# Fourier phase: evacuation of the short and left units redistributed between the scalar and vector engines, with the left_short sums moved to another PSUM bank

A Trainium2 kernel in raw Bass, reviewed for correctness before it was run.

## The reference

~~~python
import math
import jax, jax.numpy as jnp
from jax import lax
import numpy as np
D_MODEL = 1024
BATCH = 1
SEQ = 512
DEPTH = 1
DEC_BATCH = 1
DEC_SEQ = 2048
PAST_LEN = 128
MIX_WIDTH = D_MODEL
FOURIER_WIDTH = D_MODEL // 2
N_FOURIER_GROUPS = 4
FOURIER_GROUP = FOURIER_WIDTH // N_FOURIER_GROUPS
HEAD_DIM = 64
N_HEADS = (MIX_WIDTH - FOURIER_WIDTH) // HEAD_DIM
N_KV_HEADS = 2
Q_PER_KV = N_HEADS // N_KV_HEADS
ATTN_WIDTH = N_HEADS * HEAD_DIM
KV_WIDTH = N_KV_HEADS * HEAD_DIM
IN_WIDTH = FOURIER_WIDTH + ATTN_WIDTH + 2 * KV_WIDTH
WINDOW = 128
BLOCK = 128
D_FF = 4 * D_MODEL
LN_EPS = 1e-5
DEEPNORM_ALPHA = (2.0 * DEPTH) ** 0.25
DEEPNORM_BETA = (8.0 * DEPTH) ** -0.25
NEG_BIG = -1e30
kernel_name = 'hymba_fnet_swa_alibi_deepnorm_encoder'
def layer_norm(x, g, b):
    xf = x.astype(jnp.float32)
    mu = jnp.mean(xf, axis=-1, keepdims=True)
    var = jnp.mean(jnp.square(xf - mu), axis=-1, keepdims=True)
    y = (xf - mu) * lax.rsqrt(var + LN_EPS) * g.astype(jnp.float32) + b.astype(jnp.float32)
    return y.astype(x.dtype)
def alibi_slopes():
    h = jnp.arange(N_HEADS, dtype=jnp.float32)
    return jnp.exp2(-8.0 * (h + 1.0) / N_HEADS)
def fourier_mix(u, w_fourier):
    B, S, _ = u.shape
    ug = u.reshape(B, S, N_FOURIER_GROUPS, FOURIER_GROUP).astype(jnp.float32)
    f = jnp.real(jnp.fft.fft2(ug, axes=(1, 3), norm='ortho')).astype(u.dtype)
    out = jnp.einsum('bsgc,gcd->bsgd', f, w_fourier)
    return out.reshape(B, S, FOURIER_WIDTH)
def windowed_attention(q, k, v, sink_logits):
    B, S, _ = q.shape
    nb = S // BLOCK
    qb = q.reshape(B, nb, BLOCK, N_KV_HEADS, Q_PER_KV, HEAD_DIM)
    def band(t):
        t = t.reshape(B, S, N_KV_HEADS, HEAD_DIM)
        tp = jnp.pad(t, ((0, 0), (WINDOW, WINDOW), (0, 0), (0, 0)))
        tp = tp.reshape(B, nb + 2, BLOCK, N_KV_HEADS, HEAD_DIM)
        return jnp.concatenate([tp[:, :-2], tp[:, 1:-1], tp[:, 2:]], axis=2)
    kb = band(k)
    vb = band(v)
    scale = 1.0 / math.sqrt(HEAD_DIM)
    scores = jnp.einsum('bnqkgd,bnskd->bnkgqs', qb, kb,
                        preferred_element_type=jnp.float32) * scale
    qi = jnp.arange(BLOCK)
    si = jnp.arange(3 * BLOCK)
    rel = si[None, :] - WINDOW - qi[:, None]
    dist = jnp.abs(rel).astype(jnp.float32)
    key_pos = jnp.arange(nb)[:, None] * BLOCK + si[None, :] - WINDOW
    valid = (jnp.abs(rel) <= WINDOW)[None, :, :] & ((key_pos >= 0) & (key_pos < S))[:, None, :]
    slopes = alibi_slopes().reshape(N_KV_HEADS, Q_PER_KV)
    scores = scores - slopes[:, :, None, None] * dist
    scores = jnp.where(valid[None, :, None, None], scores, NEG_BIG)
    sink = sink_logits.astype(jnp.float32).reshape(N_KV_HEADS, Q_PER_KV)[None, None, :, :, None, None]
    m = jnp.maximum(jnp.max(scores, axis=-1, keepdims=True), sink)
    p = jnp.exp(scores - m)
    denom = jnp.sum(p, axis=-1, keepdims=True) + jnp.exp(sink - m)
    probs = (p / denom).astype(v.dtype)
    out = jnp.einsum('bnkgqs,bnskd->bnqkgd', probs, vb)
    return out.reshape(B, S, ATTN_WIDTH)
def encoder_layer(x, w_in, w_fourier, sink_logits, w_out, ln_mix_g, ln_mix_b,
                  w_ff1, w_ff2, ln_ffn_g, ln_ffn_b):
    proj = x @ w_in
    c1 = FOURIER_WIDTH
    c2 = c1 + ATTN_WIDTH
    c3 = c2 + KV_WIDTH
    u = proj[..., :c1]
    q = proj[..., c1:c2]
    k = proj[..., c2:c3]
    v = proj[..., c3:]
    heads = jnp.concatenate([fourier_mix(u, w_fourier),
                             windowed_attention(q, k, v, sink_logits)], axis=-1)
    x = layer_norm(DEEPNORM_ALPHA * x + heads @ w_out, ln_mix_g, ln_mix_b)
    h = jnp.square(jax.nn.relu(x @ w_ff1))
    x = layer_norm(DEEPNORM_ALPHA * x + h @ w_ff2, ln_ffn_g, ln_ffn_b)
    return x
def trunk(x, ln_emb_g, ln_emb_b, w_in, w_fourier, sink_logits, w_out, ln_mix_g, ln_mix_b,
          w_ff1, w_ff2, ln_ffn_g, ln_ffn_b):
    x = layer_norm(x, ln_emb_g, ln_emb_b)
    for l in range(DEPTH):
        x = encoder_layer(x, w_in[l], w_fourier[l], sink_logits[l], w_out[l],
                          ln_mix_g[l], ln_mix_b[l], w_ff1[l], w_ff2[l],
                          ln_ffn_g[l], ln_ffn_b[l])
    return x
def setup_inputs(seed: int = 0) -> dict:
    key = jax.random.key(seed)
    ks = jax.random.split(key, 16)
    f32 = jnp.float32
    nrm = lambda k, shape, s: jax.random.normal(k, shape, f32) * s
    return {
        'x_prompt': nrm(ks[0], (BATCH, SEQ, D_MODEL), 1.0),
        'x_sample': nrm(ks[1], (DEC_BATCH, DEC_SEQ, D_MODEL), 1.0),
        'ln_emb_g': 1.0 + nrm(ks[2], (D_MODEL,), 0.02),
        'ln_emb_b': nrm(ks[3], (D_MODEL,), 0.02),
        'w_in': nrm(ks[4], (DEPTH, D_MODEL, IN_WIDTH), D_MODEL ** -0.5),
        'w_fourier': nrm(ks[5], (DEPTH, N_FOURIER_GROUPS, FOURIER_GROUP, FOURIER_GROUP), FOURIER_GROUP ** -0.5),
        'sink_logits': nrm(ks[6], (DEPTH, N_HEADS), 0.5),
        'w_out': nrm(ks[7], (DEPTH, MIX_WIDTH, D_MODEL), DEEPNORM_BETA * MIX_WIDTH ** -0.5),
        'ln_mix_g': 1.0 + nrm(ks[8], (DEPTH, D_MODEL), 0.02),
        'ln_mix_b': nrm(ks[9], (DEPTH, D_MODEL), 0.02),
        'w_ff1': nrm(ks[10], (DEPTH, D_MODEL, D_FF), D_MODEL ** -0.5),
        'w_ff2': nrm(ks[11], (DEPTH, D_FF, D_MODEL), DEEPNORM_BETA * D_FF ** -0.5),
        'ln_ffn_g': 1.0 + nrm(ks[12], (DEPTH, D_MODEL), 0.02),
        'ln_ffn_b': nrm(ks[13], (DEPTH, D_MODEL), 0.02),
    }
def reference(x_prompt, x_sample, ln_emb_g, ln_emb_b, w_in, w_fourier, sink_logits, w_out,
              ln_mix_g, ln_mix_b, w_ff1, w_ff2, ln_ffn_g, ln_ffn_b):
    y_prompt = trunk(x_prompt, ln_emb_g, ln_emb_b, w_in, w_fourier, sink_logits, w_out,
                     ln_mix_g, ln_mix_b, w_ff1, w_ff2, ln_ffn_g, ln_ffn_b)
    y_sample = trunk(x_sample, ln_emb_g, ln_emb_b, w_in, w_fourier, sink_logits, w_out,
                     ln_mix_g, ln_mix_b, w_ff1, w_ff2, ln_ffn_g, ln_ffn_b)
    return (y_prompt, y_sample)
_drawn_inputs = setup_inputs
def setup_inputs(seed=0):
    import zlib
    import numpy as np
    out = dict(_drawn_inputs(seed))
    spreads = {}
    factors = {'ln_emb_b': 2.796,
     'sink_logits': 8.0,
     'ln_mix_g': 7.653,
     'ln_mix_b': 7.287,
     'ln_ffn_g': 8.284,
     'ln_ffn_b': 7.924}
    for name, (base, spread) in spreads.items():
        noise = np.random.default_rng([zlib.crc32(name.encode()), seed]).standard_normal(out[name].shape)
        drawn = base * np.exp(spread * noise) if base else spread * noise
        out[name] = __import__('jax').numpy.asarray(drawn.astype(out[name].dtype))
    for name, factor in factors.items():
        out[name] = (out[name] * factor).astype(out[name].dtype)
    return out
~~~

## The kernel before

This version passed the check below.

Parts that the change does not touch are left out, as marked.

~~~python
import itertools
import math
from contextlib import ExitStack
import numpy as np
import concourse.bass as bass
from concourse import mybir
F32 = mybir.dt.float32
F32R = mybir.dt.float32r
ACT = mybir.ActivationFunctionType
ALU = mybir.AluOpType
P = 128
D = 1024
KT = D // P
SEQS = ((0, 512), (512, 2048))
TOK = sum(s for _, s in SEQS)
GRP = 512
NG = TOK // GRP
TPG = GRP // P
NT = TOK // P
FOUR = 512
NFG = 4
FOURIER_HALF = P // 2
HD = 64
NH = 8
NKV = 2
QPK = NH // NKV
IN_W = FOUR + NH * HD + 2 * NKV * HD
KROW = NH * HD
VROW = KROW + NKV * HD
FROW = VROW + NKV * HD
UNITS = IN_W // P
FF = 4 * D
EPS = 1e-5
ALPHA = 2.0 ** 0.25
QSCALE = -1.0 / math.sqrt(HD)
BIG = 1e30
UP_GROUPS = ((0, 512), (1024, 384), (1792, 384))
UP_ORDER = (("P1", "A11", "B11"), ("P6", "S2", "T2"), ("P2", "A12", "B21"), ("P5", "S1", "T1"), ("P7", "S3", "T3"),
            ("P4", "A22", "T4"), ("P3", "S4", "B22"))
DOWN_ORDER = (("P1", "A11", "B11"), ("P6", "S2", "T2"), ("P2", "A12", "B21"), ("P7", "S3", "T3"), ("P5", "S1", "T1"),
              ("P4", "A22", "T4"), ("P3", "S4", "B22"))
H_ORDER = ("A11", "A12", "A22", "S1", "S2", "S3", "S4")
T_ORDER = ("T1", "T3", "T4", "T2")
X_SLOT = {b: j for j, (_, _, b) in enumerate(UP_ORDER)}
def first_pair(g):
    return sum(half // P for _, half in UP_GROUPS[:g])
def pair_of(q):
    g = max(g for g in range(len(UP_GROUPS)) if first_pair(g) <= q)
    return g, q - first_pair(g)
def split_mm(tensor, out, w_hi, w_lo, m_hi, m_lo, first, last, again=False):
    tensor.matmul(out, w_lo, m_hi, start=first, stop=False, skip_group_check=again)
    tensor.matmul(out, w_hi, m_lo, start=False, stop=False, skip_group_check=again)
# ... lines 53 to 56 left out
class Phase:
# ... lines 58 to 64 left out
    def sb(self, name, shape, dt=F32):
        return self.ctx.enter_context(self.nc.sbuf_tensor(f"{self.phase}_{name}", shape, dt))
    def ps(self, name, shape):
        return self.ctx.enter_context(self.nc.psum_tensor(f"{self.phase}_{name}", shape, F32))
    def sem(self, name):
        self.used.append(self.nc.alloc_semaphore(f"{self.phase}_{name}"))
# ... lines 71 to 73 left out
def embed_project(nc, held, x, ln_g, ln_b, w_in, ident, ident_d, xn_d, proj_d, w2_d, t_d, w1_d, ws_d, k_raw, place, load_mixing,
                  load_short_unit, load_sine_unit, load_table, stage_st, short_parts):
    FC = 3 * P
    REST = IN_W - FC
    with ExitStack() as ctx:
# ... lines 79 to 100 left out
        WR = len(w_rest)
# ... lines 102 to 116 left out
        PLAIN = FROW - FC
# ... lines 118 to 126 left out
        def _(sp):
# ... lines 128 to 157 left out
            def store_up(p):
                sp.wait_ge(quad_done, 4 * (NG - 1) + p + 1)
                to = ws_d[p * P:(p + 1) * P, :].rearrange("p (l h c) -> p l h c", l=2, h=2)
                for h in range(2):
                    sp.dma_start(to[:, :, 1 - h, :], quad[:, p, 2 * h:2 * h + 2, :]).then_inc(t_st[p], 16)
            def body(g, more, first=False):
                for j in range(TPG):
# ... lines 165 to 238 left out
        def _(dve):
# ... lines 240 to 341 left out
            for i, (raw, hi, lo) in enumerate(first_tables):
# ... lines 343 to 349 left out
                if i == 1:
                    dve.wait_ge(u_short_ld, 48)
                    fold_short(dve, u_short, half_fold, ends, bias).then_inc(short_folded, 1)
            dve.wait_ge(u_sine_ld, 64)
            fold_sine(dve, u_sine, half_fold, sine_folds)
# ... lines 355 to 395 left out
        def _(pe):
            pe.sem_inc(turned, KT)
            pe.wait_ge(ident_in, 16)
            def body(g, first):
# ... lines 400 to 415 left out
                for i, m in enumerate(order(first)):
# ... lines 417 to 419 left out
                    for k in range(KT):
# ... lines 421 to 424 left out
                        if i == 0:
                            pe.wait_ge(xt_done, g * KT + k + 1)
                        cols = slice(m * P, (m + 1) * P)
                        mm = split_mm(pe, out, w_hi[:, k, cols], w_lo[:, k, cols], xt_hi[:, k, :],
                                      xt_lo[:, k, :], k == 0, k == KT - 1)
# ... lines 430 to 433 left out
def half_sums(u, n, op):
    q, half = n // 4, n // 2
    return [(u[..., 1:q + 1], u[..., n - 1:n - 1 - q:-1], op),
            (u[..., half - 1:half - 1 - q:-1], u[..., half + 1:half + 1 + q], op)]
def end_terms(dve, ends, bias, e, u, size):
    count = u.shape[1] if len(u.shape) == 3 else 1
    first, middle = (u[:, :, at] if len(u.shape) == 3 else u[:, at:at + 1] for at in (0, size // 2))
    dve.tensor_tensor(ends[:, e:e + count, 0], first, middle, ALU.add)
    dve.tensor_tensor(ends[:, e:e + count, 1], first, middle, ALU.subtract)
    dve.drain()
    dve.tensor_scalar(bias[:, e:e + count, :], ends[:, e:e + count, :], 1.0 / math.sqrt(size), None, ALU.mult)
def fold_short(dve, u_short, half_fold, ends, bias):
    size = SEQS[0][1]
    halves = half_fold.rearrange("p h (i s) -> p h i s", i=4)
    parts = ((slice(0, 2), ALU.subtract), (slice(2, 4), ALU.add))
    for tiles, op in parts:
        for h, (a, b, _) in enumerate(half_sums(u_short[:, tiles, :], size, op)):
            dve.tensor_tensor(halves[:, h, tiles, :], a, b, op)
    end_terms(dve, ends, bias, 0, u_short[:, 2:4, :], size)
    dve.drain()
    to = u_short.rearrange("p i t -> p (i t)")[:, 0:1024].rearrange("p (k i s) -> p k i s", k=2, i=4)
    for kind in range(2):
        for tiles, op in parts:
            op = op if kind == 0 else {ALU.add: ALU.subtract, ALU.subtract: ALU.add}[op]
            last = dve.tensor_tensor(to[:, kind, tiles, :], halves[:, 0, tiles, :], halves[:, 1, tiles, :], op)
    return last
def fold_sine(dve, u, half_fold, to):
    q = SEQS[1][1] // 4
    low, high = u
# ... lines 463 to 466 left out
    for kind in range(2):
        dve.tensor_tensor(to[:, kind, :], half_fold[:, 0, :], half_fold[:, 1, :], ALU.add if kind else ALU.subtract)
def fourier(nc, held, proj_d, mixing, ident, u_short, sine_folds, short_table, tables, raw_tables, t_ld, folding, heads_d, stage_st,
            out_st, load_keys_values, load_queries):
    SHORT, LONG = (size for _, size in SEQS)
    ODD, HALF = 512, LONG // 8
    COUNT, WIDE, STEP = even_columns(LONG)
    EVEN = COUNT * STEP
    _, WIDE0, EVEN0 = even_columns(SHORT)
    ODD0 = SHORT // 4
    W, W0 = 2 * (EVEN + ODD), 2 * (EVEN0 + ODD0)
    COS_AT = (0, EVEN + ODD)
    SIN_AT = (EVEN + 2 * ODD, EVEN)
    COS0_AT = (0, EVEN0 + ODD0)
    SIN0_AT = (EVEN0 + 2 * ODD0, EVEN0)
    units = ["short", "sine0", "sine1", "left_short", "left", "cosine0", "cosine1"]
    N = len(units)
    LEFT_ROW = (HD, 0, HD + 32, 32)
    BY_ACT, BY_DVE = range(0, 5), (0, 5, 6)
    ENDS = {0: 0, 3: 2, 4: 3, 5: 4, 6: 5}
    with ExitStack() as ctx:
        al = Phase(nc, ctx, "b", held)
        chan, wf, in_ld = mixing
        half_fold, ends, bias = folding
        t_last = al.sb("t_last", [P, 2, 2, W], F32R)
        tables = [*tables, *((t_last[:, i, 0, :], t_last[:, i, 1, :]) for i in range(2))]
        z_hi = al.sb("z_hi", [P, 2, 2, 512], F32R)
        z_lo = al.sb("z_lo", [P, 2, 2, 512], F32R)
        u_a, u_b = al.sb("u_a", [P, LONG]), al.sb("u_b", [P, LONG])
        u_left = al.sb("u_left", [P, LONG + SHORT])
        y_short = al.sb("y_short", [P, NFG, EVEN0 + ODD0])
        y_long = al.sb("y_long", [P, NFG, EVEN + ODD])
        mix = al.sb("mix", [P, NFG, 2, P])
        heads_more = [al.sb(f"heads{i}", [P, LONG]) for i in range(2)]
        bank = al.ps("bank", [P, 8, 512])
        u_cos0, u_flat = u_short, u_short.rearrange("p i t -> p (i t)")
        place = [u_flat, None, u_b[:], u_left[:, LONG:], u_left[:, 0:LONG], u_flat, u_a[:]]
        out = [heads_more[0][:], u_b[:], u_left[:, 0:LONG], heads_more[0][:], heads_more[1][:]]
        t_hi_done, t_split = al.sem("t_hi_done"), al.sem("t_split")
        left_zero, fold_done = al.sem("left_zero"), al.sem("fold_done")
        u_ld = [None, *al.sems("u_ld", N - 1)]
        U_LD = {"sine0": 32, "sine1": 32, "left_short": 64, "left": 64, "cosine0": 16, "cosine1": 16}
        turned, z_hi_done, z_split = al.sem("turned"), al.sem("z_hi_done"), al.sem("z_split")
        mix_made, mix_done = al.sem("mix_made"), al.sem("mix_done")
        summed, y_act, y_dve, y_zero = al.sem("summed"), al.sem("y_act"), al.sem("y_dve"), al.sem("y_zero")
        mixed_short, short_act, short_dve = al.sem("mixed_short"), al.sem("short_act"), al.sem("short_dve")
        mixed_long, long_act, long_dve = al.sem("mixed_long"), al.sem("long_act"), al.sem("long_dve")
# ... lines 514 to 516 left out
        def folds(n):
            if n == 1:
                return sine_folds
            return place[n][:, 0:2 * (ODD0 if units[n] == "left_short" else 512)].rearrange("p (k s) -> p k s", k=2)
        def is_short(n):
            return units[n] in ("short", "left_short")
        def y_read(n, part):
            return ([(y_act, 2 * n + part + 1)] if n in BY_ACT else []) + (
                [(y_dve, 2 * BY_DVE.index(n) + part + 1)] if n in BY_DVE else [])
        def mix_bank(i):
            return 2 + 3 * (1 - i % 2)
        @block.sync
        def _(sp):
            tok0, size = SEQS[1]
            tok, tok_short = slice(tok0, tok0 + size), slice(SEQS[0][0], SEQS[0][0] + SHORT)
            def rows(at, count, cols):
                return proj_d[FROW + at:FROW + at + count, cols]
            def load_sines(i, u, loaded):
                for half in range(2):
                    sp.dma_start(u[half * HD:(half + 1) * HD, :], rows(FOUR // 2 + i * P + (1 - half) * HD, HD, tok)
                                 ).then_inc(loaded, 16)
            def load_left(cols, at, loaded):
                for g in range(NFG):
                    slot = 0 if g < 2 else 32
                    sp.dma_start(u_left[LEFT_ROW[g]:LEFT_ROW[g] + 1, at:at + cols.stop - cols.start],
                                 rows(FOUR // 2 + g * HD + slot, 1, cols)).then_inc(loaded, 16)
            for slot in range(4):
                sp.wait_ge(stage_st[slot], stores(slot) - 32)
# ... lines 545 to 555 left out
            load_keys_values(sp)
            sp.wait_ge(short_act, NFG)
            sp.wait_ge(short_dve, NFG)
            sp.dma_start(heads_d[0:FOUR, tok_short].rearrange("(g c) t -> c g t", c=P),
                         out[0].rearrange("p (g t) -> p g t", t=SHORT)).then_inc(out_st[0], 16)
            for g in range(NFG):
                sp.wait_ge(long_act, 2 * g + 2)
                sp.wait_ge(long_dve, 2 * g + 2)
# ... lines 564 to 567 left out
        def _(pool):
            pool.memset(u_left[:], 0.0).then_inc(left_zero, 1)
            pool.memset(y_short[:, :, WIDE0:EVEN0], 0.0).then_inc(y_zero, 1)
            for slot in range(4):
                pool.wait_ge(stage_st[slot], stores(slot))
# ... lines 573 to 576 left out
        def _(dve):
            def fold(n):
# ... lines 579 to 585 left out
                if cosine:
                    end_terms(dve, ends, bias, ENDS[n], u, size)
                dve.drain()
                for kind in range(2):
# ... lines 590 to 592 left out
                hi, lo = tables[2 + i]
                dve.wait_ge(t_hi_done, i + 1)
                dve.tensor_tensor(lo, raw_tables[i], hi.bitcast(F32), ALU.subtract).then_inc(t_split, 1)
            def z_low(n):
                w = folds(n).shape[2]
                for kind in range(2):
                    dve.wait_ge(z_hi_done, 2 * n + kind + 1)
                    dve.tensor_tensor(z_lo[:, n % 2, kind, 0:w], bank[:, kind, 0:w], z_hi[:, n % 2, kind, 0:w].bitcast(F32),
                                      ALU.subtract).then_inc(z_split, 1)
            def take_cosines_short():
                for part in range(2):
                    dve.wait_ge(summed, part + 1)
                    if part == 0:
                        dve.wait_ge(y_zero, 1)
                    for i in range(2):
                        for half in range(2):
                            lanes = slice(half * HD, (half + 1) * HD)
                            src, to = (bank[lanes, 4, i * ODD0:(i + 1) * ODD0], y_short[lanes, 2 * i + half, EVEN0:]
                                       ) if part else (bank[lanes, 6, i * WIDE0:(i + 1) * WIDE0],
                                                       y_short[lanes, 2 * i + half, 0:WIDE0])
                            last = dve.tensor_scalar(to, src, bias[lanes, i, part:part + 1], None, ALU.add)
                    last.then_inc(y_dve, 1)
            def take_cosines(n):
                i = n - 5
                for part in range(2):
                    dve.wait_ge(summed, 2 * n + part + 1)
                    for half in range(2):
                        lanes = slice(half * HD, (half + 1) * HD)
                        y = y_long[lanes, 2 * i + half, :]
                        src, to = (bank[lanes, 4, 0:ODD], y[:, EVEN:]) if part else (
                            bank[lanes, 2:4, 0:WIDE], y[:, 0:EVEN].rearrange("p (c w) -> p c w", w=STEP)[:, :, 0:WIDE])
                        last = dve.tensor_scalar(to, src, bias[lanes, ENDS[n], part:part + 1], None, ALU.add)
                    last.then_inc(y_dve, 1)
            def mirrored_short():
                for g in range(NFG):
                    i, o = 2 * g + 1, g * SHORT
                    dve.wait_ge(mixed_short, i + 1)
                    src = bank[:, 5 + i % 3, :]
                    dve.tensor_copy(out[0][:, o + SHORT - 2:o + SHORT // 2:-2], src[:, 1:ODD0])
                    dve.tensor_copy(out[0][:, o + SHORT - 1:o + SHORT // 2:-2], src[:, EVEN0:EVEN0 + ODD0]
                                    ).then_inc(short_dve, 1)
            def mirrored_long(g):
                i, to = 2 * g + 1, out[1 + g]
                b = mix_bank(i)
                dve.wait_ge(mixed_long, 2 * i + 1)
                if g == 2:
                    dve.wait_ge(out_st[0], 16)
                dve.tensor_copy(to[:, LONG - 2:LONG - 2 * WIDE:-2], bank[:, b, 1:WIDE])
                dve.tensor_copy(to[:, LONG - 2 * WIDE:LONG // 2:-2], bank[:, b + 1, 0:LONG // 4 - WIDE]
                                ).then_inc(long_dve, 1)
                dve.wait_ge(mixed_long, 2 * i + 2)
                dve.tensor_copy(to[:, LONG - 1:LONG // 2:-2], bank[:, b + 2, 0:ODD]).then_inc(long_dve, 1)
            z_low(0)
            table_low(0)
            z_low(1)
            table_low(1)
            take_cosines_short()
            fold(2)
            for n in range(2, N - 1):
                fold(n + 1)
                z_low(n)
            z_low(N - 1)
            take_cosines(5)
            mirrored_short()
            take_cosines(6)
            for g in range(NFG):
                mirrored_long(g)
        @block.scalar
        def _(act):
            def table_high(i):
                act.wait_ge(t_ld[i], 16)
                act.copy(tables[2 + i][0], raw_tables[i]).then_inc(t_hi_done, 1)
            def z_high(n):
                w = folds(n).shape[2]
                if n >= 2:
                    act.wait_ge(summed, 2 * (n - 1))
                for kind in range(2):
                    act.wait_ge(turned, 2 * n + kind + 1)
                    act.copy(z_hi[:, n % 2, kind, 0:w], bank[:, kind, 0:w]).then_inc(z_hi_done, 1)
            def copy_mix():
                for slot in range(4):
                    act.wait_ge(stage_st[slot], stores(slot))
                for i in range(2):
                    act.wait_ge(mix_made, i + 1)
                    act.copy(mix[:, 2 * i:2 * i + 2, :, :].rearrange("p g m d -> p (g m d)"), bank[:, 5 + i, :]
                             ).then_inc(mix_done, 1)
            def take_sines_short():
                for part in range(2):
                    act.wait_ge(summed, part + 1)
                    for half in range(2):
                        lanes = slice(half * HD, (half + 1) * HD)
                        y = y_short[lanes, 1 - half::2, :]
                        src, to = (bank[lanes, 7, 0:2 * ODD0], y[:, :, EVEN0:]) if part else (
                            bank[lanes, 5, 0:2 * WIDE0], y[:, :, 0:WIDE0])
                        last = act.copy(to, src.rearrange("p (i s) -> p i s", i=2))
                    last.then_inc(y_act, 1)
            def take_sines(n):
                for part in range(2):
                    act.wait_ge(summed, 2 * n + part + 1)
                    for half in range(2):
                        lanes = slice(half * HD, (half + 1) * HD)
                        y = y_long[lanes, 2 * (n - 1) + 1 - half, :]
                        src, to = (bank[lanes, 4, 0:ODD], y[:, EVEN:]) if part else (
                            bank[lanes, 2:4, 0:WIDE], y[:, 0:EVEN].rearrange("p (c w) -> p c w", w=STEP)[:, :, 0:WIDE])
                        last = act.copy(to, src)
                    last.then_inc(y_act, 1)
            def take_left(n):
                act.wait_ge(y_act, 2 * n)
                for part in range(2):
                    act.wait_ge(summed, 2 * n + part + 1)
                    for g in range(NFG):
                        lane = slice(LEFT_ROW[g], LEFT_ROW[g] + 1)
                        if n == 3:
                            src, to = (bank[lane, 4, 0:ODD0], y_short[lane, g, EVEN0:]) if part else (
                                bank[lane, 2, 0:WIDE0], y_short[lane, g, 0:WIDE0])
                        else:
                            y = y_long[lane, g, :]
                            src, to = (bank[lane, 4, 0:ODD], y[:, EVEN:]) if part else (
                                bank[lane, 2:4, 0:WIDE], y[:, 0:EVEN].rearrange("p (c w) -> p c w", w=STEP)[:, :, 0:WIDE])
                        last = act.activation(to, src, ACT.Identity, bias=bias[lane, ENDS[n], part:part + 1], scale=1.0)
                    last.then_inc(y_act, 1)
            def straight_short():
                for g in range(NFG):
                    i, o = 2 * g, g * SHORT
                    act.wait_ge(mixed_short, i + 1)
                    src = bank[:, 5 + i % 3, :]
                    act.copy(out[0][:, o:o + SHORT // 2 + 1:2], src[:, 0:ODD0 + 1])
                    act.copy(out[0][:, o + 1:o + SHORT // 2:2], src[:, EVEN0:EVEN0 + ODD0]).then_inc(short_act, 1)
            def straight_long(g):
                i, to = 2 * g, out[1 + g]
                b = mix_bank(i)
                act.wait_ge(mixed_long, 2 * i + 1)
                if g == 2:
                    act.wait_ge(out_st[0], 16)
                act.copy(to[:, 0:2 * WIDE - 1:2], bank[:, b, 0:WIDE])
                act.copy(to[:, 2 * WIDE:LONG // 2 + 1:2], bank[:, b + 1, 0:LONG // 4 + 1 - WIDE]).then_inc(long_act, 1)
                act.wait_ge(mixed_long, 2 * i + 2)
                act.copy(to[:, 1:LONG // 2:2], bank[:, b + 2, 0:ODD]).then_inc(long_act, 1)
            z_high(0)
            table_high(0)
            z_high(1)
            table_high(1)
            take_sines_short()
            z_high(2)
            take_sines(1)
            z_high(3)
            take_sines(2)
            copy_mix()
            z_high(4)
            take_left(3)
            z_high(5)
            take_left(4)
            z_high(6)
            straight_short()
            for g in range(NFG):
                straight_long(g)
        @block.tensor
        def _(pe):
            def turn(n):
                if n:
                    pe.wait_ge(z_split, 2 * n)
                count = folds(n).shape[2] // P
                for kind in range(2):
                    if n > 1:
                        pe.wait_ge(fold_done, 2 * (n - 2) + kind + 1)
                    for i in range(count):
                        mm = pe.transpose(bank[:, kind, i * P:(i + 1) * P], folds(n)[:, kind, i * P:(i + 1) * P], ident[:])
                    mm.then_inc(turned, 1)
            def sums(n, part):
                if n > 1 or n and part:
                    for sem, count in y_read(n - 1, part):
                        pe.wait_ge(sem, count)
                pe.wait_ge(z_split, 2 * n + part + 1)
                hi, lo = z_hi[:, n % 2, part, :], z_lo[:, n % 2, part, :]
                def product(b, at, w, row0, table, col, first, last):
                    t_hi, t_lo = table
                    return split_mm(pe, bank[:, b, at:at + w], hi[:, row0:row0 + P], lo[:, row0:row0 + P],
                                    t_hi[:, col:col + w], t_lo[:, col:col + w], first, last)
                if is_short(n):
                    for i in range(4 if n == 0 else 1):
                        sine = n == 0 and i < 2
                        col = (SIN0_AT if sine else COS0_AT)[part]
                        if n == 0:
                            b, at, w = (7 - 3 * (i // 2), i % 2 * ODD0, ODD0) if part else (5 + i // 2, i % 2 * WIDE0, WIDE0)
                        else:
                            b, at, w = (4, 0, ODD0) if part else (2, 0, WIDE0)
                        mm = product(b, at, w, i * P, short_table, col, True, True)
                else:
                    at = (SIN_AT if units[n].startswith("sine") else COS_AT)[part]
                    chunks = [(4, at, ODD)] if part else [(2 + c, at + c * STEP, WIDE) for c in range(COUNT)]
                    order = itertools.product(range(4), chunks) if n == 1 else ((k, c) for c in chunks for k in range(4))
                    for k, (b, col, w) in order:
                        if n == 1 and k >= 2:
                            pe.wait_ge(t_split, k - 1)
                        mm = product(b, 0, w, k * P, tables[k], col, k == 0, k == 3)
                mm.then_inc(summed, 1)
            def make_mix():
                pe.wait_ge(in_ld, 32)
                for sem, count in y_read(0, 0):
                    pe.wait_ge(sem, count)
                for g in range(NFG):
                    for m in range(2):
                        mm = pe.matmul(bank[:, 5 + g // 2, (g % 2 * 2 + m) * P:(g % 2 * 2 + m + 1) * P], chan[:, g, m, :],
# ... lines 796 to 798 left out
            def mix_short():
                pe.wait_ge(mix_done, 2)
                for sem, count in (*y_read(0, 1), *y_read(3, 1)):
                    pe.wait_ge(sem, count)
                for i in range(2 * NFG):
                    if i >= 3:
                        pe.wait_ge(short_act if i % 2 else short_dve, (i - 3) // 2 + 1)
                    pe.matmul(bank[:, 5 + i % 3, 0:EVEN0 + ODD0], mix[:, i // 2, i % 2, :], y_short[:, i // 2, :],
                              start=True, stop=True).then_inc(mixed_short, 1)
            def mix_long():
                for i in range(2 * NFG):
                    g = i // 2
                    b = mix_bank(i)
                    if i == 0:
                        for sem, count in (*y_read(4, 1), *y_read(5, 1), (short_act, NFG), (short_dve, NFG)):
                            pe.wait_ge(sem, count)
                    elif g == 2 and i % 2 == 0 or i == 1:
                        for sem, count in y_read(6, 1):
                            pe.wait_ge(sem, count)
                    if i >= 2:
                        pe.wait_ge(long_dve if i % 2 else long_act, 2 * g - 1)
                    for c in range(COUNT):
                        mm = pe.matmul(bank[:, b + c, 0:WIDE], mix[:, g, i % 2, :], y_long[:, g, c * STEP:c * STEP + WIDE],
                                       start=True, stop=True)
                    mm.then_inc(mixed_long, 1)
                    if i >= 2:
                        pe.wait_ge(long_dve if i % 2 else long_act, 2 * g)
                    pe.matmul(bank[:, b + 2, 0:ODD], mix[:, g, i % 2, :], y_long[:, g, EVEN:], start=True, stop=True
                              ).then_inc(mixed_long, 1)
            turn(0)
# ... lines 829 to 838 left out
def attend(nc, held, bias_d, ident, operands, load_queries, heads_d, fourier_st, ot_st, load_w_out, load_first_heads):
    AHEAD = {"scores": 6, "bias": 5, "exp": 4, "turn": 3, "high": 2, "rest": 1, "values": 0}
    NB = NT
    PT_BANK = (0, 1, 2, 0, 1, 2, 0, 1)
    PT_BACK = (2, 2, 5, 3, 3, 3, 3, 3)
    with ExitStack() as ctx:
        al = Phase(nc, ctx, "c", held)
        k_raw, vt_raw, q_raw, snk, k_ld, v_ld, q_ld, snk_in = operands
        bias = al.sb("bias", [P, NH, 3 * P])
        ka = al.sb("ka", [P, NKV, TOK], F32R)
        kb = al.sb("kb", [P, NKV, TOK], F32R)
        v_rows = al.sb("v_rows", [P, NB, NKV, HD])
        qs = al.sb("qs", [P, 2, NH, P], F32R)
        prob = al.sb("prob", [P, 4, 3 * P])
# ... lines 853 to 858 left out
        p_t = al.sb("p_t", [P, 4, 3 * P])
        o_nrm = al.sb("o_nrm", [P, 2, NH, HD])
        ot = al.sb("ot", [P, 2, 4, P])
        sc = al.ps("sc", [P, 2, 512])
# ... lines 863 to 876 left out
        FIRST, MID, LAST = (1, 2), (0, 1, 2), (0, 1)
# ... lines 878 to 881 left out
        def blocks(eng, body):
            b = 0
            while b < NB:
# ... lines 885 to 893 left out
                else:
                    body(b, b % 2, window(b), window(b + 1) if b + 1 < NB else None)
                    b += 1
        def wait(eng, sem, count):
            if not isinstance(count, int) or count > 0:
                eng.wait_ge(sem, count)
        def at(stage, b, s, h, kbs, nxt):
            h += AHEAD[stage]
            if h >= NH:
# ... lines 903 to 919 left out
        def _(sp):
            sp.dma_start(bias[:], bias_d).then_inc(bias_in, 16)
            load_w_out(sp)
            def store(b, s, kbs, nxt):
# ... lines 924 to 1007 left out
        def _(act):
# ... lines 1009 to 1015 left out
            def exponentials(b, s, h, kbs):
                w = len(kbs) * P
                act.wait_ge(biased, b * NH + h + 1)
                act.activation(prob[:, h % 4, 0:w], prob[:, h % 4, 0:w], ACT.Exp, bias=nmax[:, s, h:h + 1],
                               scale=-1.0, accum_out=esum[:, s, h:h + 1]).then_inc(exp_done, 1)
            def high_p(b, s, h, kbs):
                w = len(kbs) * P
# ... lines 1023 to 1347 left out
def mlp_up(nc, held, xb_d, w1_d, ws_d, h_d, first, xb_st, h_st, h_sum_st, load_down):
    NP = FF // (2 * P)
    NPROD = len(UP_ORDER)
    W_SLOT = {"A11": (0, 0), "A12": (0, 1), "S1": (0, 2), "S2": (0, 3), "A22": (1, 0), "S3": (1, 1), "S4": (1, 2)}
    BANK = {"P1": 0, "P2": 0, "P6": 1, "P7": 1, "P5": 2, "P3": 2, "P4": 3}
    with ExitStack() as ctx:
# ... lines 1354 to 1356 left out
        NFIRST = len(x_first_ld)
# ... lines 1358 to 1381 left out
        LAST = len(UP_GROUPS) - 1
# ... lines 1383 to 1557 left out
        def _(act):
# ... lines 1559 to 1575 left out
            def wb_high(n, s):
                act.copy(wb_hi[:, 1:3, :], w_sum[:, 2:4, :])
                act.copy(wb_hi[:, 0, :], w_raw[s][:, 2, :]).then_inc(wb_hi_done, 1)
            def relu(n, c, src, w):
                if c != 12:
                    act.wait_ge(h_st[c], 16 * n + 16)
                act.wait_ge(h_summed, n + 1)
                act.activation(h[:, c // 10 - 1, c % 10 - 1, 0:w], src, ACT.Relu).then_inc(c_read[c], 1)
            def square(n, c, w):
                dst = h[:, c // 10 - 1, c % 10 - 1, 0:w]
                act.wait_ge(c_read[c], n + 2)
                act.activation(dst, dst, ACT.Square).then_inc(h_done[c], 1)
            def finish(n, c, src, w):
                act.wait_ge(c_done[c], n + (1 if c == 22 else 3))
                relu(n, c, src, w)
# ... lines 1591 to 1683 left out
def load_step(sp, step, slot, loaded, h_d, w2_d, t_d):
# ... lines 1685 to 1689 left out
    src, at = (w2_d, raw[b]) if b in raw else (t_d, T_ORDER.index(b))
    sp.dma_start(slot[:, 512:1024], src[k * P:(k + 1) * P, at * 512:at * 512 + 512]).then_inc(loaded, 16)
def mlp_down(nc, held, x1_d, h_d, w2_d, t_d, ln_g, ln_b, out_d, raw_first, op_ld, last_pair):
    NK = FF // (2 * P)
    NPROD = len(DOWN_ORDER)
    NQ = max(half for _, half in UP_GROUPS) // P
    R = 8
    LAST = len(UP_GROUPS) - 1
    steps = [(g, j, k) for g in range(len(UP_GROUPS)) for j in range(NPROD) for k in range(NK)]
    SET = {"P1": 0, "P6": 1, "P2": 0, "P7": 1, "P5": 0, "P4": 1, "P3": 0}
# ... lines 1700 to 1702 left out
    with ExitStack() as ctx:
# ... lines 1704 to 1900 left out
        def _(pe):
            FREED = {"P1": ("P4", -1), "P6": ("P3", -1), "P2": ("P1", 0), "P7": ("P6", 0), "P5": ("P2", 0),
                     "P4": ("P7", 0), "P3": ("P5", 0)}
            AGAIN = ("P2", "P7", "P3")
# ... lines 1905 to 1917 left out
            TAIL = len(steps) - 6
# ... lines 1919 to 1929 left out
def build(nc, d, s, y):
    held = []
    with ExitStack() as ctx:
        ident = ctx.enter_context(nc.sbuf_tensor("ac_ident", [P, P], F32))
        snk = ctx.enter_context(nc.sbuf_tensor("c_snk", [P, NH], F32))
        ctx.enter_context(nc.sbuf_tensor("pad", [P, 24], F32))
        vt_raw = ctx.enter_context(nc.sbuf_tensor("c_vt_raw", [P, TOK], F32))
        wf = vt_raw[:, 0:NFG * P].rearrange("p (g d) -> p g d", d=P)
        chan = vt_raw[:, NFG * P:3 * NFG * P].rearrange("p (g i r) -> p g i r", i=2, r=P)
        q_raw = ctx.enter_context(nc.sbuf_tensor("c_q_raw", [P, 2, NH, P], F32))
        k_raw = ctx.enter_context(nc.sbuf_tensor("c_k_raw", [P, NKV, TOK], F32))
        u_short = q_raw[:].rearrange("p s h t -> p (s h t)").rearrange("p (i t) -> p i t", t=SEQS[0][1])
        u_short_ld = nc.alloc_semaphore("b_u_short_ld")
# ... lines 1943 to 1946 left out
        t_raw_ld = [nc.alloc_semaphore(f"b_t_raw_ld{i}") for i in range(5)]
        in_ld, snk_in, v_ld = (nc.alloc_semaphore(name) for name in ("b_in_ld", "c_snk_in", "c_v_ld"))
        k_ld = [nc.alloc_semaphore(f"c_k_ld{g}") for g in range(NG)]
# ... lines 1950 to 1961 left out
        u_sine_ld = nc.alloc_semaphore("b_u_sine_ld")
        stage_st = [nc.alloc_semaphore(f"a_stage_st{slot}") for slot in range(4)]
# ... lines 1964 to 1976 left out
        with ExitStack() as over:
            for i, width in enumerate((wide[0], wide[1], wide[1])):
                if i == 2:
                    at = 2 * (wide[0] + wide[1])
                    rest = over.enter_context(nc.sbuf_tensor("b_folding", [P, (TPG + 3) * D - at], F32))
                tile = over.enter_context(nc.sbuf_tensor(f"b_table{i}", [P, 2, width], F32R))
# ... lines 1983 to 1986 left out
        place_ab = parts.enter_context(nc.sbuf_tensor("ab_place", [P, (TPG + 3) * D + 4 * IN_W], F32))
# ... lines 1988 to 1992 left out
        with ExitStack() as stages:
            q_ld = [nc.alloc_semaphore(f"c_q_ld{slot}") for slot in range(2)]
            out_st = [nc.alloc_semaphore(f"b_out_st{i}") for i in range(5)]
            q_view = s["proj"][0:KROW, :].rearrange("(h d) t -> d h t", d=HD)
            def load_keys_values(sp):
# ... lines 1998 to 2003 left out
                sp.dma_start(vt_raw[:], s["proj"][VROW:FROW, :]).then_inc(v_ld, 16)
            def load_queries(pool, b, slot=None):
                slot = b if slot is None else slot
                for half in range(2):
# ... lines 2008 to 2012 left out
            x_more = stages.enter_context(nc.sbuf_tensor("u_x_first", [P, 3, 4 * 512], F32))
# ... lines 2014 to 2020 left out
            x_ld = [nc.alloc_semaphore(f"u_x_first_ld{j}") for j in range(3)]
            w_ld = [nc.alloc_semaphore(f"u_w_ld{slot}") for slot in range(2)]
            w_out_ld = [nc.alloc_semaphore(f"d_w_ld{k}") for k in range(KT)]
            ot_st = [nc.alloc_semaphore(f"c_ot_st{slot}") for slot in range(2)]
            mixed_st = [nc.alloc_semaphore(f"d_mixed_st{slot}") for slot in range(2)]
# ... lines 2026 to 2033 left out
            with ExitStack() as mixing:
                place = mixing.enter_context(nc.sbuf_tensor("d_place", [P, KT * D], F32))
                h_raw = mixing.enter_context(nc.sbuf_tensor("d_h_raw", [P, 2, KT, P], F32))
                xn = mixing.enter_context(nc.sbuf_tensor("d_xn", [P, 2, D], F32))
                h_ld = [nc.alloc_semaphore(f"d_h_ld{slot}") for slot in range(2)]
                xn_ld = [nc.alloc_semaphore(f"d_xn_ld{slot}") for slot in range(2)]
# ... lines 2040 to 2052 left out
            h_st = {c: nc.alloc_semaphore(f"u_h{c}_st") for c in (11, 21, 22)}
            h_sum_st = nc.alloc_semaphore("u_h_sum_st")
            op_ld = [nc.alloc_semaphore(f"e_op_ld{slot}") for slot in range(8)]
# ... lines 2056 to 2063 left out
def kernel(x_prompt, x_sample, ln_emb_g, ln_emb_b, w_in, w_fourier, sink_logits, w_out, ln_mix_g, ln_mix_b,
# ... lines 2065 to 2080 left out
    d = {k: nc.dram_tensor(k, v.shape, F32, kind="ExternalInput").ap() for k, v in host.items()}
# ... lines 2082 to 2084 left out
    s = {k: nc.dram_tensor(f"s_{k}", shape, F32, kind="Internal").ap() for k, shape in scratch.items()}
    y = nc.dram_tensor("y", (TOK, D), F32, kind="ExternalOutput").ap()
# ... lines 2087 to 2090 left out
~~~

## The change

The change takes work off the vector engine early in the Fourier phase: the scalar engine now evacuates all of the short unit in `take_short`, adding the cosine bias with an Identity activation. The sums of `left_short` move to bank 7, so the tensor engine can form them without waiting for the sine results in banks 2 to 4 to be drained, and `left` can follow `sine1` directly. The four single-row copies of `left` are split, groups 0 and 1 on the scalar engine and groups 2 and 3 on the vector engine. `z_high(4)` moves ahead of `copy_mix`, so the next operand is ready sooner.

~~~diff
--- before.py
+++ after.py
@@ -481,9 +481,10 @@
     SIN0_AT = (EVEN0 + 2 * ODD0, EVEN0)
     units = ["short", "sine0", "sine1", "left_short", "left", "cosine0", "cosine1"]
     N = len(units)
     LEFT_ROW = (HD, 0, HD + 32, 32)
-    BY_ACT, BY_DVE = range(0, 5), (0, 5, 6)
+    BY_ACT, BY_DVE = range(0, 5), (4, 5, 6)
+    LEFT_SHORT = ((7, 0), (7, 256))
     ENDS = {0: 0, 3: 2, 4: 3, 5: 4, 6: 5}
     with ExitStack() as ctx:
         al = Phase(nc, ctx, "b", held)
         chan, wf, in_ld = mixing
@@ -598,21 +599,8 @@
                 for kind in range(2):
                     dve.wait_ge(z_hi_done, 2 * n + kind + 1)
                     dve.tensor_tensor(z_lo[:, n % 2, kind, 0:w], bank[:, kind, 0:w], z_hi[:, n % 2, kind, 0:w].bitcast(F32),
                                       ALU.subtract).then_inc(z_split, 1)
-            def take_cosines_short():
-                for part in range(2):
-                    dve.wait_ge(summed, part + 1)
-                    if part == 0:
-                        dve.wait_ge(y_zero, 1)
-                    for i in range(2):
-                        for half in range(2):
-                            lanes = slice(half * HD, (half + 1) * HD)
-                            src, to = (bank[lanes, 4, i * ODD0:(i + 1) * ODD0], y_short[lanes, 2 * i + half, EVEN0:]
-                                       ) if part else (bank[lanes, 6, i * WIDE0:(i + 1) * WIDE0],
-                                                       y_short[lanes, 2 * i + half, 0:WIDE0])
-                            last = dve.tensor_scalar(to, src, bias[lanes, i, part:part + 1], None, ALU.add)
-                    last.then_inc(y_dve, 1)
             def take_cosines(n):
                 i = n - 5
                 for part in range(2):
                     dve.wait_ge(summed, 2 * n + part + 1)
@@ -622,8 +610,17 @@
                         src, to = (bank[lanes, 4, 0:ODD], y[:, EVEN:]) if part else (
                             bank[lanes, 2:4, 0:WIDE], y[:, 0:EVEN].rearrange("p (c w) -> p c w", w=STEP)[:, :, 0:WIDE])
                         last = dve.tensor_scalar(to, src, bias[lanes, ENDS[n], part:part + 1], None, ALU.add)
                     last.then_inc(y_dve, 1)
+            def take_left_rest(n, part):
+                dve.wait_ge(summed, 2 * n + part + 1)
+                for g in (2, 3):
+                    lane = slice(LEFT_ROW[g], LEFT_ROW[g] + 1)
+                    y = y_long[lane, g, :]
+                    src, to = (bank[lane, 4, 0:ODD], y[:, EVEN:]) if part else (
+                        bank[lane, 2:4, 0:WIDE], y[:, 0:EVEN].rearrange("p (c w) -> p c w", w=STEP)[:, :, 0:WIDE])
+                    last = dve.tensor_scalar(to, src, bias[lane, ENDS[n], part:part + 1], None, ALU.add)
+                last.then_inc(y_dve, 1)
             def mirrored_short():
                 for g in range(NFG):
                     i, o = 2 * g + 1, g * SHORT
                     dve.wait_ge(mixed_short, i + 1)
@@ -645,13 +642,16 @@
             z_low(0)
             table_low(0)
             z_low(1)
             table_low(1)
-            take_cosines_short()
             fold(2)
             for n in range(2, N - 1):
                 fold(n + 1)
+                if n == 5:
+                    take_left_rest(4, 0)
                 z_low(n)
+                if n == 5:
+                    take_left_rest(4, 1)
             z_low(N - 1)
             take_cosines(5)
             mirrored_short()
             take_cosines(6)
@@ -675,17 +675,26 @@
                 for i in range(2):
                     act.wait_ge(mix_made, i + 1)
                     act.copy(mix[:, 2 * i:2 * i + 2, :, :].rearrange("p g m d -> p (g m d)"), bank[:, 5 + i, :]
                              ).then_inc(mix_done, 1)
-            def take_sines_short():
+            def take_short():
                 for part in range(2):
                     act.wait_ge(summed, part + 1)
+                    if part == 0:
+                        act.wait_ge(y_zero, 1)
                     for half in range(2):
                         lanes = slice(half * HD, (half + 1) * HD)
                         y = y_short[lanes, 1 - half::2, :]
                         src, to = (bank[lanes, 7, 0:2 * ODD0], y[:, :, EVEN0:]) if part else (
                             bank[lanes, 5, 0:2 * WIDE0], y[:, :, 0:WIDE0])
-                        last = act.copy(to, src.rearrange("p (i s) -> p i s", i=2))
+                        act.copy(to, src.rearrange("p (i s) -> p i s", i=2))
+                    for i in range(2):
+                        for half in range(2):
+                            lanes = slice(half * HD, (half + 1) * HD)
+                            src, to = (bank[lanes, 4, i * ODD0:(i + 1) * ODD0], y_short[lanes, 2 * i + half, EVEN0:]
+                                       ) if part else (bank[lanes, 6, i * WIDE0:(i + 1) * WIDE0],
+                                                       y_short[lanes, 2 * i + half, 0:WIDE0])
+                            last = act.activation(to, src, ACT.Identity, bias=bias[lanes, i, part:part + 1], scale=1.0)
                     last.then_inc(y_act, 1)
             def take_sines(n):
                 for part in range(2):
                     act.wait_ge(summed, 2 * n + part + 1)
@@ -699,13 +708,14 @@
             def take_left(n):
                 act.wait_ge(y_act, 2 * n)
                 for part in range(2):
                     act.wait_ge(summed, 2 * n + part + 1)
-                    for g in range(NFG):
+                    for g in range(NFG if n == 3 else 2):
                         lane = slice(LEFT_ROW[g], LEFT_ROW[g] + 1)
                         if n == 3:
-                            src, to = (bank[lane, 4, 0:ODD0], y_short[lane, g, EVEN0:]) if part else (
-                                bank[lane, 2, 0:WIDE0], y_short[lane, g, 0:WIDE0])
+                            b, at = LEFT_SHORT[part]
+                            src, to = (bank[lane, b, at:at + ODD0], y_short[lane, g, EVEN0:]) if part else (
+                                bank[lane, b, at:at + WIDE0], y_short[lane, g, 0:WIDE0])
                         else:
                             y = y_long[lane, g, :]
                             src, to = (bank[lane, 4, 0:ODD], y[:, EVEN:]) if part else (
                                 bank[lane, 2:4, 0:WIDE], y[:, 0:EVEN].rearrange("p (c w) -> p c w", w=STEP)[:, :, 0:WIDE])
@@ -731,15 +741,15 @@
             z_high(0)
             table_high(0)
             z_high(1)
             table_high(1)
-            take_sines_short()
+            take_short()
             z_high(2)
             take_sines(1)
             z_high(3)
             take_sines(2)
+            z_high(4)
             copy_mix()
-            z_high(4)
             take_left(3)
             z_high(5)
             take_left(4)
             z_high(6)
@@ -758,10 +768,10 @@
                     for i in range(count):
                         mm = pe.transpose(bank[:, kind, i * P:(i + 1) * P], folds(n)[:, kind, i * P:(i + 1) * P], ident[:])
                     mm.then_inc(turned, 1)
             def sums(n, part):
-                if n > 1 or n and part:
-                    for sem, count in y_read(n - 1, part):
+                if n > 1 and n != 3 or n and part:
+                    for sem, count in y_read({3: 0, 4: 2}.get(n, n - 1), part):
                         pe.wait_ge(sem, count)
                 pe.wait_ge(z_split, 2 * n + part + 1)
                 hi, lo = z_hi[:, n % 2, part, :], z_lo[:, n % 2, part, :]
                 def product(b, at, w, row0, table, col, first, last):
@@ -774,9 +784,9 @@
                         col = (SIN0_AT if sine else COS0_AT)[part]
                         if n == 0:
                             b, at, w = (7 - 3 * (i // 2), i % 2 * ODD0, ODD0) if part else (5 + i // 2, i % 2 * WIDE0, WIDE0)
                         else:
-                            b, at, w = (4, 0, ODD0) if part else (2, 0, WIDE0)
+                            (b, at), w = LEFT_SHORT[part], ODD0 if part else WIDE0
                         mm = product(b, at, w, i * P, short_table, col, True, True)
                 else:
                     at = (SIN_AT if units[n].startswith("sine") else COS_AT)[part]
                     chunks = [(4, at, ODD)] if part else [(2 + c, at + c * STEP, WIDE) for c in range(COUNT)]
~~~

## The check

The check is the build for the chip, then a run in the instruction-level simulator with its race detector on. The run must end, and the outputs must be finite and agree with the reference within bounds. The ways it can end:

A. it passes
B. a data race: two accesses to the same memory (SBUF, PSUM or DRAM) that nothing orders, a PSUM bank conflict among them
C. a semaphore race: a wait that different increments can meet, or an increment or clear that is not ordered with a wait and can change what the wait sees
D. deadlock or hang: instructions wait on each other for ever, whether the build finds the cycle, the simulator stops, or the run times out
E. NaN or inf turns up in an output or on the way
F. wrong values: finite, but they differ from the reference by more than the check allows
G. a read of memory that was never written or still holds another tile's data, or an access out of bounds
H. the build refuses the kernel: no space, an operand or instruction that the hardware rules do not allow, or a check of the builder such as low-precision accumulation
I. the chip stops the program with an error

## The review, before the run

**Semaphore counts.** `y_act` gets two increments each from `take_short` (1, 2), `take_sines(1)` (3, 4), `take_sines(2)` (5, 6), `take_left(3)` (7, 8) and `take_left(4)` (9, 10). `y_dve` gets 1, 2 from `take_left_rest`, 3, 4 from `take_cosines(5)` and 5, 6 from `take_cosines(6)`. With `BY_DVE = (4, 5, 6)`, `y_read` gives exactly these values. Each semaphore has one producing engine, so no wait can be met by a foreign increment.

**Reuse of banks 2, 3 and 4.** `sums(4, part)` now waits on `y_read(2, part)`, which is `y_act` 5 or 6, the drain of `sine1`. `sums(5, part)` waits for `y_act` 9 or 10 and `y_dve` 1 or 2, so both halves of `left` are read first. Bank 4 after `short` is protected by `sums(1, 1)` waiting for `y_act` 2. Safe.

**Banks 5 and 6.** `make_mix` waits for `y_act` 1, which now covers bank 6 as well, because the increment sits on the last activation. Safe.

**`bias` read by the scalar engine.** `fold_short` writes it, drains, and the vector engine later issues `z_low(0)`. `summed` depends on `z_split`, so `take_short` comes after the write.

**`y_short` padding.** The `y_zero` wait moved to the scalar engine. `mix_short` needs `y_act` 2, so the zeros are ordered before its read.

**`y_long`, written by two engines.** `take_left_rest` overwrites lanes 96 (g=2) and 32 (g=3), which `take_sines(2)` filled. It waits for `summed` 9 and 10, and the tensor engine passed `y_act` 5 and 6 before producing those. Ordered.

**Scalar and vector engines on the same banks in `left`.** The scalar engine reads lanes 64 and 0, the vector engine lanes 96 and 32. These are four different quadrants. The Trainium skill's PSUM page says different quadrants of one bank do not collide.

**Deadlock.** `take_left_rest(4, 0)` stands before `z_low(5)` and needs only `sums(4, 0)`, which needs `z_low(4)`. `copy_mix` after `z_high(4)` needs `turn(4)`. `mix_short` already had to follow `turn(4)`, because it waited on `take_left(3)`. No cycle, with transposes one unit ahead.

**Shapes and numerics.** Bank 7 holds `0:WIDE0` and `256:384`, which are disjoint. Each product is a closed accumulation group, so a second `start` in the bank loses nothing. Identity with scale 1.0 matches the former add.

**Bank 7 deserves the least trust.** `LEFT_SHORT = ((7, 0), (7, 256))` puts both parts of `left_short` in one bank, over all 128 partitions. Previously they used banks 2 and 4.

`sums(3, 0)` raises `summed` to 7, and `take_left(3)` may then read bank 7, columns `0:WIDE0`, at lanes 64, 0, 96 and 32. `sums(3, 1)` writes columns 256 to 383 of that bank. Its waits are `y_read(0, 1)`, which is `y_act` 2 and long since met, and `z_split` 8. Neither involves the part 0 read, which is not reported until `y_act` 7.

In the other direction, the scalar engine waits for `summed` 7, not 8, before that read. It has also passed `z_high(4)`, hence `turn(4)`, and `copy_mix`, hence `make_mix`. Either would order the read after `sums(3, 1)` only if it followed `sums(3, 1)` on the tensor engine. That loop is not shown.

The double-buffered `z_hi` and the order `z_high(n + 1)` before draining unit n suggest that `turn(4)` precedes `sums(3, 1)`. The choice of bank 7 alone suggests that banks 5 and 6 already hold the mix, so `make_mix` is earlier too. The write and the read are then unordered in the same bank and the same quadrants. The PSUM page calls this a collision even at disjoint columns.

In time the read probably comes later, behind two 512-wide copies in `z_high(4)` and two more in `copy_mix`. A detector that goes by ordering would still report it. One that compares only bytes would not.

Chances: A 34%, B 55%, C 1%, D 4%, E 1%, F 2%, G 1%, H 1%, I 1%.

Forecast: B

## The result

The version failed with a data race.

~~~text
PsumBankConflict: PSUM bank conflict (core 0): Activation READ(b_bank) and the earlier PE WRITE(b_bank) both use PSUM bank 7, partitions 64-95, and nothing orders them: the earlier instruction is PE instruction #1504 and engine Activation is only synchronized with PE instructions through #1501. Two engines may not access one 2048-byte PSUM bank within the same 32-partition quadrant at the same time, reads included and whether or not their bytes overlap (here partitions 0-127 on PE and 64-64 on Activation): the bank is one single-ported RAM per partition and the hardware does not arbitrate. On trn2 the NEFF runs to completion and NRT reports TRAINIUM_NC_ERROR_TYPE_PSUM_COLLISION (NRT_EXEC_COMPLETED_WITH_ERR, code 1004), a colliding read can return corrupted data and a colliding Activation or DVE write is mostly dropped; measured for every pairing of a PE write, an Activation read or write and a DVE read or write in one block, clean across quadrants and across banks. Order the two with a semaphore wait, or put them on different banks. (neuron-cc's scheduler fences such pairs, in a pass concourse does not run; Tile serializes the accesses to each PSUM bank.)
Prior Instruction I-2211 :  PE Matmult out=[dt.float32@b_bank_set+3840:[[4096, 128], [1, 128]]] in=[dt.float32r@b_table0_set+272:[[1088, 128], [1, 128]], dt.float32r@b_z_hi_set+1536:[[2048, 128], [1, 128]]] start_tensor_calc=False stop_tensor_calc=True tile_size=(128, 128) tile_position=(0, 0)  update:S[b_summed]++1
Current Instruction I-1977 : ACT Activation wait:S[b_summed]>=7 out=[dt.float32@b_y_short_set+69632:[[1088, 1], [1, 130]]] in=[dt.float32@b_bank_set+265728:[[4096, 1], [1, 130]], dt.float32@b_folding_set+119824:[[1856, 1], [1, 1]], 1, 0] func=ActivationFunctionType.Identity 
~~~

## The repair

A later version passed the same check. Against the failing version:

~~~diff
--- before.py
+++ after.py
@@ -477,19 +477,19 @@
     W, W0 = 2 * (EVEN + ODD), 2 * (EVEN0 + ODD0)
     COS_AT = (0, EVEN + ODD)
     SIN_AT = (EVEN + 2 * ODD, EVEN)
     COS0_AT = (0, EVEN0 + ODD0)
     SIN0_AT = (EVEN0 + 2 * ODD0, EVEN0)
     units = ["short", "sine0", "sine1", "left_short", "left", "cosine0", "cosine1"]
     N = len(units)
     LEFT_ROW = (HD, 0, HD + 32, 32)
     BY_ACT, BY_DVE = range(0, 5), (4, 5, 6)
-    LEFT_SHORT = ((7, 0), (7, 256))
+    LEFT_SHORT = (7, 4)
     ENDS = {0: 0, 3: 2, 4: 3, 5: 4, 6: 5}
     with ExitStack() as ctx:
         al = Phase(nc, ctx, "b", held)
         chan, wf, in_ld = mixing
         half_fold, ends, bias = folding
         t_last = al.sb("t_last", [P, 2, 2, W], F32R)
         tables = [*tables, *((t_last[:, i, 0, :], t_last[:, i, 1, :]) for i in range(2))]
         z_hi = al.sb("z_hi", [P, 2, 2, 512], F32R)
         z_lo = al.sb("z_lo", [P, 2, 2, 512], F32R)
@@ -706,21 +706,21 @@
                         last = act.copy(to, src)
                     last.then_inc(y_act, 1)
             def take_left(n):
                 act.wait_ge(y_act, 2 * n)
                 for part in range(2):
                     act.wait_ge(summed, 2 * n + part + 1)
                     for g in range(NFG if n == 3 else 2):
                         lane = slice(LEFT_ROW[g], LEFT_ROW[g] + 1)
                         if n == 3:
-                            b, at = LEFT_SHORT[part]
-                            src, to = (bank[lane, b, at:at + ODD0], y_short[lane, g, EVEN0:]) if part else (
-                                bank[lane, b, at:at + WIDE0], y_short[lane, g, 0:WIDE0])
+                            b = LEFT_SHORT[part]
+                            src, to = (bank[lane, b, 0:ODD0], y_short[lane, g, EVEN0:]) if part else (
+                                bank[lane, b, 0:WIDE0], y_short[lane, g, 0:WIDE0])
                         else:
                             y = y_long[lane, g, :]
                             src, to = (bank[lane, 4, 0:ODD], y[:, EVEN:]) if part else (
                                 bank[lane, 2:4, 0:WIDE], y[:, 0:EVEN].rearrange("p (c w) -> p c w", w=STEP)[:, :, 0:WIDE])
                         last = act.activation(to, src, ACT.Identity, bias=bias[lane, ENDS[n], part:part + 1], scale=1.0)
                     last.then_inc(y_act, 1)
             def straight_short():
                 for g in range(NFG):
                     i, o = 2 * g, g * SHORT
@@ -763,35 +763,35 @@
                     pe.wait_ge(z_split, 2 * n)
                 count = folds(n).shape[2] // P
                 for kind in range(2):
                     if n > 1:
                         pe.wait_ge(fold_done, 2 * (n - 2) + kind + 1)
                     for i in range(count):
                         mm = pe.transpose(bank[:, kind, i * P:(i + 1) * P], folds(n)[:, kind, i * P:(i + 1) * P], ident[:])
                     mm.then_inc(turned, 1)
             def sums(n, part):
-                if n > 1 and n != 3 or n and part:
-                    for sem, count in y_read({3: 0, 4: 2}.get(n, n - 1), part):
+                if n > 1 or n and part:
+                    for sem, count in y_read({(3, 0): 0, (4, 0): 2}.get((n, part), n - 1), 1 if n == 3 else part):
                         pe.wait_ge(sem, count)
                 pe.wait_ge(z_split, 2 * n + part + 1)
                 hi, lo = z_hi[:, n % 2, part, :], z_lo[:, n % 2, part, :]
                 def product(b, at, w, row0, table, col, first, last):
                     t_hi, t_lo = table
                     return split_mm(pe, bank[:, b, at:at + w], hi[:, row0:row0 + P], lo[:, row0:row0 + P],
                                     t_hi[:, col:col + w], t_lo[:, col:col + w], first, last)
                 if is_short(n):
                     for i in range(4 if n == 0 else 1):
                         sine = n == 0 and i < 2
                         col = (SIN0_AT if sine else COS0_AT)[part]
                         if n == 0:
                             b, at, w = (7 - 3 * (i // 2), i % 2 * ODD0, ODD0) if part else (5 + i // 2, i % 2 * WIDE0, WIDE0)
                         else:
-                            (b, at), w = LEFT_SHORT[part], ODD0 if part else WIDE0
+                            b, at, w = LEFT_SHORT[part], 0, ODD0 if part else WIDE0
                         mm = product(b, at, w, i * P, short_table, col, True, True)
                 else:
                     at = (SIN_AT if units[n].startswith("sine") else COS_AT)[part]
                     chunks = [(4, at, ODD)] if part else [(2 + c, at + c * STEP, WIDE) for c in range(COUNT)]
                     order = itertools.product(range(4), chunks) if n == 1 else ((k, c) for c in chunks for k in range(4))
                     for k, (b, col, w) in order:
                         if n == 1 and k >= 2:
                             pe.wait_ge(t_split, k - 1)
                         mm = product(b, 0, w, k * P, tables[k], col, k == 0, k == 3)
~~~

## Which parts matter

Each of these was run through the same check:

- only the part of the repair at lines 715 to 717 (from `b, at = LEFT_SHORT[part]`) of the failing version: was refused by the build ("ValueError: Slice must be None, int, slice, DynSlice, or RuntimeValue /   line 2020, in build: fourier(nc, held, s["proj"], (chan, wf, in_ld), ident, u_short, sine_folds, split_tables[0], split_tables[1:], long_raw, /   line 660, in fourier: @block.scalar")
- only the part of the repair at lines 772 to 773 (from `if n > 1 and n != 3 or n and part:`) of the failing version: failed with a data race, as before
- only the part of the repair at lines 788 to 788 (from `(b, at), w = LEFT_SHORT[part], ODD0 if part else WIDE0`) of the failing version: was refused by the build ("ValueError: Slice must be None, int, slice, DynSlice, or RuntimeValue /   line 759, in fourier: @block.tensor /   line 840, in _: sums(n, 0)")
- the repair without its part at lines 486 to 486 (from `LEFT_SHORT = ((7, 0), (7, 256))`) of the failing version: was refused by the build ("ValueError: Slice must be None, int, slice, DynSlice, or RuntimeValue /   line 2020, in build: fourier(nc, held, s["proj"], (chan, wf, in_ld), ident, u_short, sine_folds, split_tables[0], split_tables[1:], long_raw, /   line 660, in fourier: @block.scalar")
- the repair without its part at lines 772 to 773 (from `if n > 1 and n != 3 or n and part:`) of the failing version: failed with a data race, as before

## Why

The fault is `LEFT_SHORT = ((7, 0), (7, 256))`, taken together with the waits that went with it. Both parts of `left_short` land in PSUM bank 7, and each product covers all 128 partitions. Nothing orders the write of part 1 against the read of part 0.

The offsets in the message decode exactly.

- **The write.** `b_bank_set+3840` is 7 × 512 + 256, which is bank 7, column 256, 128 columns wide. Its stationary operand `b_z_hi_set+1536` is slot 1, part 1. This is `sums(3, 1)`, and its last matmul raises `summed` to 8.
- **The read.** `b_bank_set+265728` is 64 × 4096 + 3584, which is partition 64, bank 7, column 0, 130 columns. It waits for `summed` ≥ 7. This is the first copy (g = 0) of part 0 in `take_left(3)`.

The order of events follows. `sums(3, 0)` finishes and `summed` becomes 7. The tensor engine goes on to `sums(3, 1)`. Its `y_read(0, 1)` is `y_act` ≥ 2, met long before, and `z_split` ≥ 8 says nothing about the part 0 read. That read is not reported before `y_act` 7.

The scalar engine waits for `summed` 7 and not 8 before that read, so it may read while the write is in flight. The columns are disjoint, but the bank and quadrant are the same.

The message puts the write at PE #1504 and the scalar engine's knowledge at #1501. The difference fits three matmuls per `split_mm`, of which two are printed. It also shows that `z_high(4)` and `copy_mix` gave no later ordering, so the tensor-engine work they waited for lies at or before #1501.

The repair does two things that belong together.

- **Separate banks.** `LEFT_SHORT = (7, 4)` puts part 1 in bank 4, so the reported pair no longer shares a bank.
- **Waits for bank 4.** `sums(3, 1)` now waits for `y_read(2, 1)`, `y_act` 6, so `sine1` has been read out of bank 4. `sums(4, 1)` now waits for `y_read(3, 1)`, `y_act` 8, so `left_short` has been read out before `left` overwrites it.

The runs of parts agree. The new waits alone still race, because bank 7 is still shared. The new banks without the waits also race. The text of that run is not shown. By the code it should be bank 4, since the drain waits would then be `y_act` 2 for `sums(3, 1)` and `y_act` 6 for `sums(4, 1)`.

The hunks in `take_left` and in the short branch of `sums` adapt to the new form of `LEFT_SHORT`, with both parts starting at column 0. The mixtures of the two forms that were run were refused by the build with a slice error. They order nothing by themselves.

The repair cures the fault rather than hiding it: the conflicting pair is in different banks, and the reuse of bank 4 is fenced by semaphores.

The evidence does not settle whether the new `y_act` 2 wait in `sums(3, 0)` is needed. `sums(1, 1)` already waits for that value, `z_split` 7 depends on `z_high(3)`, which stands behind `take_short` in the scalar engine's queue, and the calling loop is left out above. No run isolates it.

## On a chip

Yes, it can do harm if the two accesses overlap in time: the Trainium skill's page "PSUM — Partial Sum Buffer" says a tensor-engine write against a scalar-engine read in one bank and quadrant, even at disjoint columns, raises `PSUM_COLLISION` (status 1004) and can return wrong data to the reader. Nothing shown says how often they would overlap here.

## The review in hindsight

The review was right and named the exact pair. The deciding step was to compare the waits of `sums(3, 1)`, "`y_act` 2 and long since met, and `z_split` 8", with the read that is "not reported until `y_act` 7". It then checked the other direction, where the scalar engine waits for `summed` 7 and not 8.

It left open whether `z_high(4)` and `copy_mix` might order the two by accident. It inferred from the double buffering and the choice of bank that they do not, and the #1501 in the message confirms that.

It also refused to let disjoint columns excuse a shared bank. It listed "`0:WIDE0` and `256:384`, which are disjoint" only for the accumulation groups, and judged the collision by bank and quadrant.

One gap remains. It did not examine `sums(3, 0)` overwriting bank 7 after `take_short` reads it. The condition `n > 1 and n != 3 or n and part` gives that call no drain wait at all. The `y_act` 2 wait in `sums(1, 1)` covers it if that call comes earlier, and no fault was reported there.

## What to carry to other kernels

When results that had separate PSUM banks are packed into one, check ordering by bank and 32-partition quadrant. Disjoint columns do not help. If one engine drains the first part while another is still producing the second, either a wait must join the two or the banks or quadrants must differ.

When a result moves to another bank, rework the waits for both neighbours: the earlier contents that must be drained, and the later write that must wait for the new reader. Here new banks without new waits raced, and new waits without new banks raced too.
